# A change to a kernel

A Trainium2 kernel in raw Bass. Each change is traced through the code before it is run; then its result is given, and at the end why.

## The inputs

From the reference program:

~~~python
D_MODEL = 2048
BATCH = 1
SEQ = 256
DEPTH = 1
DEC_BATCH = 8
DEC_SEQ = 8
PAST_LEN = 2048
PAGE_SIZE = 128
MIX_WIDTH = D_MODEL
POOL_WIDTH = MIX_WIDTH // 2
POOL_WINDOWS = (2, 4, 8, 16)
POOL_GROUPS = len(POOL_WINDOWS)
POOL_GROUP_DIM = POOL_WIDTH // POOL_GROUPS
POOL_CACHE = max(POOL_WINDOWS) - 1
HG_WIDTH = MIX_WIDTH - POOL_WIDTH
HG_HEAD_DIM = 128
HG_HEADS = HG_WIDTH // HG_HEAD_DIM
CHUNK = 16
D_FF = ((8 * D_MODEL // 3 + 255) // 256) * 256
IN_COLS = POOL_WIDTH + 4 * HG_WIDTH
EPS = 1e-6
kernel_name = "hybrid_pool_hgrn2_decode_step"
_drawn_inputs = setup_inputs
def setup_inputs(seed: int = 0) -> dict:
    key = jax.random.key(seed)
    ks = jax.random.split(key, 20)
    nrm = lambda k, s, sc: jax.random.normal(k, s, jnp.float32) * sc
    return {
        "x_prompt": nrm(ks[0], (BATCH, SEQ, D_MODEL), 1.0),
        "x_sample": nrm(ks[1], (DEC_BATCH, DEC_SEQ, D_MODEL), 1.0),
        "cache_pool": nrm(ks[2], (DEPTH, DEC_BATCH, POOL_CACHE, POOL_WIDTH), 1.0),
        "state_hgrn": nrm(ks[3], (DEPTH, DEC_BATCH, HG_HEADS, HG_HEAD_DIM, HG_HEAD_DIM), 0.3),
        "lb_param": nrm(ks[4], (DEPTH + 1, HG_WIDTH), 0.1),
        "norm1": 1.0 + nrm(ks[5], (DEPTH, D_MODEL), 0.02),
        "w_in": nrm(ks[6], (DEPTH, D_MODEL, IN_COLS), D_MODEL ** -0.5),
        "w_pool": nrm(ks[7], (DEPTH, POOL_GROUPS, POOL_GROUP_DIM, POOL_GROUP_DIM), POOL_GROUP_DIM ** -0.5),
        "pool_scale": 1.0 + nrm(ks[8], (DEPTH, POOL_WIDTH), 0.02),
        "hg_norm": 1.0 + nrm(ks[9], (DEPTH, HG_WIDTH), 0.02),
        "w_o": nrm(ks[10], (DEPTH, MIX_WIDTH, D_MODEL), MIX_WIDTH ** -0.5),
        "norm2": 1.0 + nrm(ks[11], (DEPTH, D_MODEL), 0.02),
        "w_gate": nrm(ks[12], (DEPTH, D_MODEL, D_FF), D_MODEL ** -0.5),
        "w_up": nrm(ks[13], (DEPTH, D_MODEL, D_FF), D_MODEL ** -0.5),
        "w_down": nrm(ks[14], (DEPTH, D_FF, D_MODEL), D_FF ** -0.5),
        "norm_f": 1.0 + nrm(ks[15], (D_MODEL,), 0.02),
    }
def setup_inputs(seed=0):
    import zlib
    import numpy as np
    out = dict(_drawn_inputs(seed))
    spreads = {}
    factors = {'pool_scale': 5.481, 'hg_norm': 7.692, 'norm2': 4.665, 'norm_f': 2.739}
    for name, (base, spread) in spreads.items():
        noise = np.random.default_rng([zlib.crc32(name.encode()), seed]).standard_normal(out[name].shape)
        drawn = base * np.exp(spread * noise) if base else spread * noise
        out[name] = __import__('jax').numpy.asarray(drawn.astype(out[name].dtype))
    for name, factor in factors.items():
        out[name] = (out[name] * factor).astype(out[name].dtype)
    return out
~~~

## The kernel

This version passes the check below. Parts that the changes do not touch are left out, as marked.

~~~python
from contextlib import ExitStack
import concourse.bass as bass
from concourse import mybir
F32 = mybir.dt.float32
F32R = mybir.dt.float32r
BF16 = mybir.dt.bfloat16
U32 = mybir.dt.uint32
ALU = mybir.AluOpType
ACT = mybir.ActivationFunctionType
MUL, ADD, SUB = ALU.mult, ALU.add, ALU.subtract
P = 128
D = 2048
KD = D // P
HD = D // 2
TP, NB, TS = 256, 8, 8
NS = NB * TS
HB, HS = NB // 2, NS // 2
N = TP + NS
CH = 128
NC = TP // CH
PW = 1024
# ... lines 22 to 25 left out
HEADS = 8
# ... lines 27 to 31 left out
LP, LS = 7, 3
PARAMS = (("norm1", KD), ("norm2", KD), ("norm_f", KD), ("lb_param", 2 * HEADS),
          ("pool_scale", PW // P), ("hg_norm", HEADS))
C_ID = 0
# ... lines 36 to 39 left out
C_IC = C_BM + NB // 2
C_END = C_IC + NG * 16
# ... lines 42 to 51 stand in the diff
def constant_table(np):
# ... lines 53 to 70 left out
def hybrid_kernel(nc, x_prompt, x_sample, cache_pool, state_hgrn, lb_param, norm1, w_in, w_pool, pool_scale,
# ... lines 72 to 77 left out
    win_v, wo_v = by_rows(w_in[0]), by_rows(w_o[0])
    wg_v, wu_v, wd_v = by_rows(w_gate[0]), by_rows(w_up[0]), by_rows(w_down[0])
    ctx = ExitStack()
    with ctx:
        def keep(name, shape, dt=F32):
            return ctx.enter_context(nc.sbuf_tensor(name, shape, dt))
        def region(stack, tensors):
            return [stack.enter_context(nc.sbuf_tensor(n, s, d)) for n, s, d in tensors]
# ... lines 86 to 88 left out
        def sem(name):
            return ctx.enter_context(nc.semaphore(name))
# ... lines 91 to 101 left out
        ones = keep("ones_mat", [P, P])
        meanc = keep("mean_cols", [P, 2])
# ... lines 104 to 109 stand in the diff
        bp_hi = keep("mp_hi", [P, HEADS, N], F32R)
        bp_lo = keep("mp_lo", [P, HEADS, N], F32R)
# ... lines 112 to 114 left out
        bh_hi = keep("mh_hi", [P, HEADS, N], F32R)
        bh_lo = keep("mh_lo", [P, HEADS, N], F32R)
        xt, = passing([("xt", [P, 3, D], F32)])
# ... lines 118 to 120 left out
        with ExitStack() as st:
            region(st, [("pad_ffn", [P, 10 * N], F32)])
# ... lines 123 to 129 stand in the diff
        km = region(early, [(f"km{l}", [P, CH], F32) for l in range(LP)])
        ks = [kx0[:, TP:N]] + [t[:, :] for t in region(early, [(f"ks{l}", [P, NS], F32) for l in range(1, LS + 1)])]
        junk, = passing([("junk", [P, 1024], BF16)])
        UW = CACHE + TP + NB * (CACHE + TS)
        uu, wa, wb, pooled, tails = passing([
# ... lines 135 to 141 stand in the diff
        k3, v3 = region(late, [("k3", [3 * HS, 2, P], F32R), ("v3", [3 * HS, 2, P], F32R)])
# ... lines 143 to 150 stand in the diff
        zb, (SA, SB, SC, TV, TK, OT) = bank[:2], bank[2:]
        ident = cst[:, C_ID:C_ID + P]
        def pcol(name, i):
            at = 0
            for n, r in PARAMS:
                if n == name:
                    return par[:, bass.ds(i + at, 1)]
                at += r
        raw_loaded = [sem("raw_loaded0"), sem("raw_loaded1")]
        hi_ready, lo_ready, piece_used, unit_read = (sem(n) for n in ("hi_ready", "lo_ready", "piece_used", "unit_read"))
# ... lines 161 to 164 left out
        fill_done, par_t, par_ready, lb_max, lb_exp, lb_ready = (
            sem(n) for n in ("fill_done", "par_t", "par_ready", "lb_max", "lb_exp", "lb_ready"))
        dve_link, newton_step = sem("dve_link"), sem("newton_step")
        ss_ready, rms_std, rms_diag, rms_bcast, rms_ready, stat_mm = (
            sem(n) for n in ("ss_ready", "rms_std", "rms_diag", "rms_bcast", "rms_ready", "stat_mm"))
        xt_t, xres_act, ahi_ready, alo_ready = (
            sem(n) for n in ("xt_t", "xres_act", "ahi_ready", "alo_ready"))
        t_ones, tails_ready, sc_zero, acc_zero, pad_zero, cache_tr, cache_in, win_step, win_ready, fix_ready, pooled_ready = (
            sem(n) for n in ("t_ones", "tails_ready", "sc_zero", "acc_zero", "pad_zero", "cache_tr", "cache_in", "win_step", "win_ready", "fix_ready",
# ... lines 174 to 192 stand in the diff
        x2_scaled, x2_sq, x2_acc, last_sq, y_tr, y_copied, y_rec, y_scaled_a, y_scaled_v = (
            sem(n) for n in ("x2_scaled", "x2_sq", "x2_acc", "last_sq", "y_tr", "y_copied", "y_rec", "y_scaled_a",
                             "y_scaled_v"))
        block = ctx.enter_context(nc.Block())
        def after(eng, semaphore, value):
            if not isinstance(value, int) or value > 0:
                eng.wait_ge(semaphore, value)
# ... lines 200 to 204 left out
        HALF = ((0, 8), (8, 16))
# ... lines 206 to 208 left out
        def blocks_of(ap, level, n):
            return ap[:, 0:n].rearrange("p (m a j) -> p m a j", a=2, j=2 ** level)
        def times(level, n, lo, t0=0):
            m, m0 = n // 2 ** (level + 1), t0 // 2 ** (level + 1)
            return tl[level][:, m0:m0 + m, lo:lo + 2].unsqueeze(3).to_broadcast([P, m, 2, 2 ** level])
# ... lines 214 to 235 left out
        def _(sp):
            def load(n, par_, view, tiles, col):
                after(sp, lo_ready, 2 * n - 2)
                k0, nk = tiles
                sp.dma_start(raw[:, par_, 0:nk * P].rearrange("p (k c) -> p k c", c=P),
                             view[:, bass.ds(k0, nk), bass.ds(col, P)]).then_inc(raw_loaded[par_], 16)
# ... lines 242 to 252 left out
            sp.dma_start(cache_t[:, :], cache_pool[0].rearrange("b t c -> (b t) c")).then_inc(cache_loaded, 16)
            load(2, 0, win_v, (0, KD), 2 * P)
            sp.dma_start(cst[:, C_AI:C_END], consts[:, C_AI:C_END]).then_inc(masks_loaded, 16)
            sp.dma_start(wp[:, :, :, :], w_pool[0].rearrange("g (k p) d -> p g k d", p=P)).then_inc(wp_loaded, 16)
            load(3, 1, win_v, (0, KD), 3 * P)
# ... lines 258 to 274 stand in the diff
            with sp.Fori(0, BLOCKS) as b:
                with sp.Fori(0, KB) as j:
# ... lines 277 to 289 left out
        def _(pe):
            def unit(n, par_, rhs, halves=HALF, between=(None, None), tile_wait=None,
# ... lines 292 to 320 left out
            def token_stats(out_bank, parts, which, signal):
                for i, (t0, t1) in enumerate(((0, P), (P, TP), (TP, N))):
                    for src in parts:
                        last = pe.matmul(out_bank[0:t1 - t0, i:i + 1], src[:, t0:t1], meanc[:, which:which + 1],
                                         start=src is parts[0], stop=src is parts[-1])
                last.then_inc(signal, 1)
            def to_all(out_bank, signal):
                pe.matmul(out_bank[:, 0:TP].rearrange("p (c t) -> p c t", c=2)[:, 0, :], ones[:, :], dg[:, 0:P],
                          start=True, stop=True)
                pe.matmul(out_bank[:, P:TP], ones[:, :], dg[:, P:TP], start=True, stop=True)
                pe.matmul(out_bank[:, TP:N], ones[0:NS, :], dg[0:NS, TP:N], start=True, stop=True).then_inc(signal, 1)
# ... lines 332 to 404 left out
            def rec_scores(r, n):
# ... lines 406 to 416 left out
                def level(bk, at, l):
                    return pe.matmul(bk[:, at:at + P].rearrange("p (m j) -> p m j", j=2 ** l),
                                     km[l][:, :], right_half(qr[l][:, 0:TP], l), start=True, stop=True)
                for l in range(4, LP):
# ... lines 421 to 428 stand in the diff
                last.then_inc(sc_mm, 1)
                for l in range(4):
                    last = level(SB, l * P, l)
# ... lines 432 to 447 stand in the diff
                pe.wait_ge(sc_put, PUTS * r + LP - 4)
                for c in range(NC):
# ... lines 450 to 493 stand in the diff
                if k >= HEADS:
                    pe.wait_ge(gm_hi, k - HEADS + 1)
                    pe.wait_ge(gm_lo, k - HEADS + 1)
            unit(O0, 0, m_rhs, tile_wait=m_tile)
# ... lines 498 to 553 left out
        def _(act):
            def split_hi(n, par_, halves=HALF):
                act.wait_ge(raw_loaded[par_], 8 * (n - par_) + 16)
                for p, tiles in enumerate(halves):
                    hi_piece(n, par_, p, tiles)
# ... lines 559 to 625 left out
            for g in range(NG):
# ... lines 627 to 631 left out
                    state_copy(g - 1)
# ... lines 633 to 652 stand in the diff
                act.activation(kt[:, 0:2, :], TK[:, 0:TP].rearrange("p (c v) -> p c v", c=2), ACT.Copy)
# ... lines 654 to 657 left out
                for i in range(2):
                    rows = slice(i * HS, (i + 1) * HS)
                    act.activation(vt[rows, 2, :], TV[rows, TP + i * P:TP + (i + 1) * P], ACT.Copy)
                act.activation(v3[:, :, :], TV[0:3 * HS, TP:TP + 2 * P].rearrange("p (i v) -> p i v", i=2), ACT.Copy)\
# ... lines 662 to 670 stand in the diff
                act.dma_start(s0[:, :, :], state_hgrn[0, :, bass.ds(h, 1), :, :].rearrange("b o k v -> k (b o) v"))\
                   .then_inc(s0_loaded, 16)
            def rec_stores(r):
                act.wait_ge(s2_ready, r + 1)
                act.dma_start(hgrn_prompt[0, 0, bass.ds(r, 1), :, :].rearrange("o k v -> k (o v)"), s2[:, :])\
                   .then_inc(s2_stored, 16)
# ... lines 677 to 726 stand in the diff
            act.wait_ge(st_copied, NG)
            act.dma_start(pool_sample[0].rearrange("b t c -> (b t) c"), st_s[:, :]).then_inc(out_done, 16)
            act.dma_start(pool_prompt[0, 0], st_p[:, :]).then_inc(out_done, 16)
# ... lines 730 to 757 stand in the diff
                act.activation(a_hi[:, j, :], x1[:, j, :], ACT.Copy, scale=pcol("norm2", j)).then_inc(h2_hi, 1)
# ... lines 759 to 843 left out
        def _(dve):
# ... lines 845 to 849 left out
            def split_lo(n, par_, halves=HALF):
                for p, tiles in enumerate(halves):
                    lo_piece(n, par_, p, tiles)
# ... lines 853 to 859 left out
            def scaled(n, par_, out):
                done(n)
                return dve.tensor_tensor(out, zb[par_][:, 0:N], rbc[:, :], MUL)
# ... lines 863 to 868 left out
            def split_rest(out_lo, src, out_hi):
                return dve.tensor_tensor(out_lo, src, out_hi.bitcast(F32), SUB)
# ... lines 871 to 876 stand in the diff
            dve.tensor_copy(par[:, 0:KD], TK[:, 0:KD]).then_inc(par_ready, 1)
            dve.wait_ge(par_ready, 1)
            def lower_bound_max():
# ... lines 880 to 883 left out
                rows = par[:, lb0:lb0 + 2 * HEADS].rearrange("p (r h) -> p r h", r=2)
                link(dve.tensor_tensor(lbt[:, 0, :], rows[:, 0, :], rows[:, 1, :], ALU.max))
                dve.tensor_tensor(lbt[:, 1, :], rows[:, 0, :], lbt[:, 0, :], SUB)
                dve.tensor_tensor(lbt[:, 2, :], rows[:, 1, :], lbt[:, 0, :], SUB).then_inc(lb_max, 1)
            def lower_bound():
                dve.wait_ge(lb_exp, 1)
# ... lines 890 to 896 stand in the diff
                if k % 2 == 1:
# ... lines 898 to 900 left out
                src = (x1[:, k, :], bk[:, 0:N])[k % 2]
# ... lines 902 to 922 left out
            def diagonals(src, signal):
                dve.tensor_tensor(dg[:, 0:TP].rearrange("p (c t) -> p c t", c=2),
                                  ident.unsqueeze(1).to_broadcast([P, 2, P]),
                                  stat[:, src:src + 2].unsqueeze(2).to_broadcast([P, 2, P]), MUL)
                dve.tensor_scalar(dg[0:NS, TP:N], ident[0:NS, 0:NS], stat[0:NS, src + 2:src + 3], None, MUL)\
                   .then_inc(signal, 1)
# ... lines 929 to 990 left out
            def products(h):
# ... lines 992 to 994 left out
                for l in range(LP):
                    if l:
                        dve.wait_ge(prod_ready, LP * h + l)
                    m = (N if l < LS else TP) // 2 ** (l + 1)
                    dve.tensor_tensor(tl[l + 1][:, 0:m // 2, 1:3], prod_in(l, 1), prod_in(l, 2), MUL)\
                       .then_inc(prod_ready, 1)
            def queries(h):
# ... lines 1002 to 1014 stand in the diff
            def rec_scores(r):
# ... lines 1016 to 1038 left out
            def rec_sample_lo(r):
                for rows, t3, bk, ready, signal in ((slice(2 * HS, 3 * HS), v3, TV, vt_ready, v3_lo),
                                                    (slice(HS, 2 * HS), k3, TK, kt_ready, k3_lo)):
                    dve.wait_ge(ready, r + 1)
                    split_rest(t3[rows, :, :], bk[rows, TP:TP + 2 * P].rearrange("p (i v) -> p i v", i=2),
                               t3[rows, :, :]).then_inc(signal, 1)
            def rec_state(r):
# ... lines 1046 to 1051 left out
            def rec_sample_state(r):
                dve.wait_ge(sn_mm, r + 1)
                dve.wait_ge(sdec_ready, r + 1)
                for i, bk in enumerate((SA, SB)):
# ... lines 1056 to 1130 stand in the diff
            pool_means(NG - 1)
            dve.wait_ge(t_ones, 1)
# ... lines 1133 to 1162 stand in the diff
                    split_lo(O0 + 1 + j, 1 - k)
                    done(O0 + j)
                    dve.tensor_tensor(x1[:, j, :], x1[:, j, :], zb[k][:, 0:N], ADD).then_inc(unit_read, 1)
# ... lines 1166 to 1168 left out
            def ffn(b, first, final):
# ... lines 1170 to 1177 left out
                def pair(j, halves):
                    n = n0 + 2 * j
                    split_lo(n + 1, 1)
                    scaled(n, 0, zg[:, :]).then_inc(unit_read, 1)
                    split_lo(n + 2, 0, halves)
                    up(n + 1, KB * b + j, j)
# ... lines 1184 to 1191 stand in the diff
                    rms_row(2)
                    scaled(n0, 0, zg[:, :]).then_inc(unit_read, 1)
# ... lines 1194 to 1240 left out
        def _(pool):
# ... lines 1242 to 1281 left out
            def keys(h):
# ... lines 1283 to 1291 left out
                for l in range(LP):
# ... lines 1293 to 1310 left out
                    if l < LS:
# ... lines 1312 to 1357 stand in the diff
                pool.wait_ge(unit_read, O0 + j + 1)
                pool.tensor_tensor(sq[:, :], x1[:, j, :], x1[:, j, :], MUL).then_inc(x1_sq, 1)
                pool.wait_ge(x1_sq, j + 1)
                pool.tensor_tensor(acc[:, :], acc[:, :], sq[:, :], ADD).then_inc(x1_acc, 1)
# ... lines 1362 to 1391 left out
~~~

## The check

Each version is built for the chip and then run in the instruction-level simulator with its race detector on. The run must end, and the outputs must be finite and agree with the reference within bounds. A version can fail by a data race, a semaphore race, a deadlock, NaN or inf, wrong values, a read of memory that it has not written, or a refusal by the build. The simulator fills memory that was never written with NaN and refuses most reads of bytes that still belong to an earlier tile.

## Change 1, to the kernel above

~~~diff
--- before.py
+++ after.py
@@ -42,10 +42,10 @@
 U0 = 0
 H0 = PW // P
 EARLY = 5
-W2 = H0 + 6
-W7 = W2 + 4 * EARLY
-G0 = W7 + 3
+L0 = H0 + 4 * EARLY
+G0 = L0 + 3 * (HEADS - EARLY)
 O0 = G0 + HEADS - EARLY
+QSTEP = 40
 F0 = O0 + KD
 PER_BLOCK = 2 * KB + KD
 PUTS = LP + LS + 2
@@ -104,6 +104,7 @@
         rbc = keep("rms_bc", [P, N])
         stat = keep("stat", [P, 12])
         lbt = keep("lb_tmp", [P, 6, HEADS])
+        oss = keep("o_square_sums", [P, 3])
         epst = keep("eps_col", [P, 1])
         warm = keep("sqrt_warm", [P, 2])
         h_hi, h_lo = passing([("h_hi", [P, KB, N], F32R), ("h_lo", [P, KB, N], F32R)])
@@ -123,7 +124,7 @@
             yt, = region(st, [("yt", [P, 3, D], F32)])
         early = ExitStack()
         zf, = region(early, [("zf", [P, N], F32)])
-        zq, sgm, qq = region(early, [(n, [P, N], F32) for n in ("zq", "sgm", "qq")])
+        zq, ga = region(early, [(n, [P, N], F32) for n in ("zq", "ga")])
         tl = region(early, [(f"t{l}", [P, (N if l <= LS else TP) // 2 ** (l + 1), 4], F32) for l in range(LP + 1)])
         qr = region(early, [(f"qr{l}", [P, N if l <= LS else TP], F32) for l in range(LP + 1)])
         kx0, kp = region(early, [("kx0", [P, N], F32), ("kp", [P, TP], F32)])
@@ -135,7 +136,9 @@
             ("uu", [P, 2, 2, UW], F32), ("wa", [P, 2, UW], F32), ("wb", [P, 2, UW], F32), ("pooled", [P, 2, N], F32),
             ("tails", [P, 2, NB * CACHE + CACHE], F32)])
         late = ExitStack()
-        vv, osb, on = region(late, [(n, [P, N], F32) for n in ("vv", "osb", "on")])
+        vv, = region(late, [("vv", [P, N], F32)])
+        onb, = region(late, [("onb", [P, 2, N], F32)])
+        tm, qm = region(late, [("tm", [P, 3, P], F32), ("qm", [P, NB * QSTEP], F32)])
         vt, kt = region(late, [("vt", [P, 3, P], F32), ("kt", [P, 2, P], F32)])
         sc, scs = region(late, [("sc", [P, NC, CH], F32), ("scs", [NS, NS], F32)])
         s0, sn = region(late, [("s0", [P, NB, P], F32), ("sn", [P, NB, P], F32)])
@@ -143,8 +146,6 @@
         vm, = region(late, [("vm", [3 * HS, 2, HB, P], F32R)])
         s1, s2, dg = region(late, [("s1", [P, P], F32), ("s2", [P, P], F32), ("dg", [P, N], F32)])
         k_rep = dg
-        osq = dg
-        go = on
         late.close()
         early.close()
         bank = [ctx.enter_context(nc.psum_tensor(f"bank{i}", [P, 512], F32)) for i in range(8)]
@@ -174,19 +175,18 @@
                              "pooled_ready"))
         pool_mm, mp_hi_s, mp_lo_s, st_tr, st_copied, out_done = (
             sem(n) for n in ("pool_mm", "mp_hi_s", "mp_lo_s", "st_tr", "st_copied", "out_done"))
-        zf_sig, f_ready, prod_ready, zq_sig, q_ready, qr_ready, kx_ready, km_ready = (
-            sem(n) for n in ("zf_sig", "f_ready", "prod_ready", "zq_sig", "q_ready",
-                             "qr_ready", "kx_ready", "km_ready"))
+        zf_tanh, f_ready, prod_ready, q_ready, qr_ready, qm_ready, kx_ready, km_ready = (
+            sem(n) for n in ("zf_tanh", "f_ready", "prod_ready", "q_ready", "qr_ready", "qm_ready", "kx_ready",
+                             "km_ready"))
         v_tr, k_tr, vt_ready, kt_ready, vm_ready, sc_mm, sc_put, put_go = (
             sem(n) for n in ("v_tr", "k_tr", "vt_ready", "kt_ready", "vm_ready", "sc_mm", "sc_put", "put_go"))
         v_thrice, k_thrice, v3_lo, k3_lo = (sem(n) for n in ("v_thrice", "k_thrice", "v3_lo", "k3_lo"))
         st_mm, s1_ready, s2_ready, s2_stored, sdec_ready, sn_mm, sn_ready, sn_stored = (
             sem(n) for n in ("st_mm", "s1_ready", "s2_ready", "s2_stored", "sdec_ready", "sn_mm", "sn_ready", "sn_stored"))
-        o_mm, o_read, ostat_mm, ostd, orec, odiag, obc_mm, on_ready, mh_hi_s, mh_lo_s = (
-            sem(n) for n in ("o_mm", "o_read", "ostat_mm", "ostd", "orec", "odiag", "obc_mm", "on_ready", "mh_hi_s",
-                             "mh_lo_s"))
-        g_sig, g_act, osum, gated, gm_hi, gm_lo = (
-            sem(n) for n in ("g_sig", "g_act", "osum", "gated", "gm_hi", "gm_lo"))
+        o_mm, o_squared, o_std, o_rec, o_scaled, o_back, o_kept = (
+            sem(n) for n in ("o_mm", "o_squared", "o_std", "o_rec", "o_scaled", "o_back", "o_kept"))
+        g_act, gated, gm_hi, gm_lo, oss_fill, qm_zero = (
+            sem(n) for n in ("g_act", "gated", "gm_hi", "gm_lo", "oss_fill", "qm_zero"))
         x1_sq, x1_acc, h2_hi, h2_lo = (sem(n) for n in ("x1_sq", "x1_acc", "h2_hi", "h2_lo"))
         gate_act, hid_ready, hid_hi, hid_lo = (
             sem(n) for n in ("gate_act", "hid_ready", "hid_hi", "hid_lo"))
@@ -258,17 +258,16 @@
             with sp.Fori(2, (H0 // 2)) as i:
                 for k in range(2):
                     load(2 * i + k, k, win_v, (0, KD), (2 * i + k) * P)
-            for h in range(2):
+            with sp.Fori(0, EARLY) as h:
+                for j, part in enumerate((2, 1, 3, 4)):
+                    load(H0 + 4 * h + j, j % 2, win_v, (0, KD), part * PW + h * P)
+            for h in range(EARLY, HEADS):
                 for j, part in enumerate((2, 1, 3)):
-                    load(H0 + 3 * h + j, (3 * h + j) % 2, win_v, (0, KD), part * PW + h * P)
-            with sp.Fori(0, EARLY) as i:
-                load(W2 + 4 * i, 0, win_v, (0, KD), 4 * PW + i * P)
-                for j, part in enumerate((2, 1, 3)):
-                    load(W2 + 4 * i + 1 + j, 1 - j % 2, win_v, (0, KD), part * PW + (i + 2) * P)
-            for j, part in enumerate((2, 1, 3)):
-                load(W7 + j, j % 2, win_v, (0, KD), part * PW + (HEADS - 1) * P)
+                    n = L0 + 3 * (h - EARLY) + j
+                    load(n, n % 2, win_v, (0, KD), part * PW + h * P)
             for g in range(EARLY, HEADS):
-                load(G0 + g - EARLY, 1 - (g - EARLY) % 2, win_v, (0, KD), 4 * PW + g * P)
+                n = G0 + g - EARLY
+                load(n, n % 2, win_v, (0, KD), 4 * PW + g * P)
             with sp.Fori(0, KD // 2) as i:
                 for k in range(2):
                     load(O0 + 2 * i + k, k, wo_v, (0, KD), (2 * i + k) * P)
@@ -421,8 +420,8 @@
                     last = level(SC, (l - 4) * P, l)
                 last.then_inc(sc_mm, 1)
                 for c, own in enumerate((kx0[:, 0:CH], kx0[:, CH:TP])):
-                    pe.matmul(SA[:, c * CH:(c + 1) * CH], own, qq[:, c * CH:(c + 1) * CH], start=True, stop=True)
-                last = pe.matmul(SA[0:NS, TP:N], ks[0], qq[:, TP:N], start=True, stop=True)
+                    pe.matmul(SA[:, c * CH:(c + 1) * CH], own, zq[:, c * CH:(c + 1) * CH], start=True, stop=True)
+                last = pe.matmul(SA[0:NS, TP:N], ks[0], zq[:, TP:N], start=True, stop=True)
                 for l in range(LS):
                     last = pe.matmul(SA[0:NS, N + 32 * l:N + 32 * l + 32].rearrange("p (m j) -> p m j", j=2 ** l),
                                      ks[l], right_half(qr[l][:, TP:N], l), start=True, stop=True)
@@ -432,16 +431,18 @@
                 last.then_inc(sc_mm, 1)
                 pe.wait_ge(unit_read, n)
                 pe.wait_ge(v_thrice, r + 1)
-                after(pe, ostd, r)
                 pe.transpose(TV[:, 0:P], vv[:, 0:P], ident)
                 pe.transpose(TV[:, P:TP], vv[:, P:TP], ident)
                 sample_thrice(TV, v_rep).then_inc(v_tr, 1)
             def rec_s0(r):
                 pe.wait_ge(s0_loaded, 16 * (r + 1))
-                after(pe, on_ready, r)
-                for b in range(NB):
-                    t = slice(TP + b * TS, TP + (b + 1) * TS)
-                    pe.matmul(OT[:, t], s0[:, b, :], qr[LS][:, t], start=(b == 0), stop=False)
+                pe.wait_ge(qm_ready, r + 1)
+                out = OT[:, TP:TP + P]
+                for i in range(HB):
+                    for j in range(2):
+                        b = HB * j + i
+                        at = QSTEP * b - TS * i
+                        pe.matmul(out[j * HS:(j + 1) * HS, :], qm[:, at:at + HS], s0[:, b, :], start=(i == 0), stop=False)
             def rec_state(r):
                 pe.wait_ge(vt_ready, r + 1)
                 pe.wait_ge(kt_ready, r + 1)
@@ -450,44 +451,57 @@
                     last = pe.matmul(SC[:, c * P:(c + 1) * P], kt[:, c, :], vt[:, c, :], start=True, stop=True)
                 last.then_inc(st_mm, 1)
             def rec_out(r):
-                rec_s0(r)
+                if isinstance(r, int) and r > EARLY:
+                    pe.wait_ge(o_kept, r - EARLY)
+                else:
+                    after(pe, gated, r)
                 pe.wait_ge(s1_ready, r + 1)
                 pe.wait_ge(sc_put, PUTS * (r + 1))
-                pe.matmul(OT[:, 0:CH], vt[:, 0, :], sc[:, 0, :], start=False, stop=False)
-                pe.matmul(OT[:, CH:TP], vt[:, 1, :], sc[:, 1, :], start=False, stop=False)
-                pe.matmul(OT[:, CH:TP], s1[:, :], qr[LP][:, CH:TP], start=False, stop=False)
-                pe.matmul(OT[:, TP:N], vt[0:NS, 2, :], scs[:, :], start=False, stop=True).then_inc(o_mm, 1)
+                pe.matmul(OT[:, 0:P], sc[:, 0, :], vt[:, 0, :], start=True, stop=True)
+                pe.matmul(OT[:, P:TP], sc[:, 1, :], vt[:, 1, :], start=True, stop=False)
+                pe.matmul(OT[:, P:TP], qr[LP][:, CH:TP], s1[:, :], start=False, stop=True)
+                rec_s0(r)
+                pe.matmul(OT[0:NS, TP:TP + P], scs[:, :], vt[0:NS, 2, :], start=False, stop=True).then_inc(o_mm, 1)
                 pe.wait_ge(vm_ready, r + 1)
                 pe.wait_ge(k3_lo, r + 1)
                 for i, bk in enumerate((SA, SB)):
                     last = pe.matmul(bk[:, :].rearrange("p (b v) -> p b v", v=P), k3[:, i, :], vm[:, i, :, :],
                                      start=True, stop=True)
                 last.then_inc(sn_mm, 1)
-            def rec_stat(r):
-                pe.wait_ge(o_read, 2 * (r + 1))
-                token_stats(TV, (osq,), 1, ostat_mm)
-            def rec_bcast(r):
-                pe.wait_ge(odiag, r + 1)
-                to_all(OT, obc_mm)
-            def window(n, par_, r, count):
+            def rec_back(r):
+                pe.wait_ge(o_scaled, r + 1)
+                pe.transpose(OT[:, 0:P], tm[:, 0, :], ident)
+                pe.transpose(OT[:, P:TP], tm[:, 1, :], ident)
+                pe.transpose(OT[:, TP:N], tm[0:NS, 2, :], ident[0:NS, 0:NS]).then_inc(o_back, 1)
+            def scored(n, par_, r):
                 unit(n, par_, a_rhs, between=(lambda: rec_scores(r, n), lambda: rec_state(r)))
-                unit(n + 1, 1 - par_, a_rhs, between=(lambda: rec_out(r), lambda: rec_stat(r)))
-                unit(n + 2, par_, a_rhs, between=(None, lambda: rec_bcast(r)))
-                if count == 4:
-                    unit(n + 3, 1 - par_, a_rhs)
+            def put_out(n, par_, r):
+                unit(n, par_, a_rhs, between=(lambda: rec_out(r), None))
+            def turned_back(n, par_, r):
+                unit(n, par_, a_rhs, between=(None, lambda: rec_back(r)))
             unit(H0, 0, a_rhs, between=(lambda: pool_states(NG - 1), None))
             unit(H0 + 1, 1, a_rhs)
             unit(H0 + 2, 0, a_rhs, between=(lambda: pool_product(NG - 1), None))
-            window(H0 + 3, 1, 0, 3)
-            with pe.Fori(0, EARLY) as i:
-                window(W2 + 4 * i, 0, i + 1, 4)
-            window(W7, 0, HEADS - 2, 3)
-            def last_bcast(k):
-                if k == HEADS:
-                    rec_bcast(HEADS - 1)
-            unit(G0, 1, a_rhs, between=(lambda: rec_scores(HEADS - 1, G0), lambda: rec_state(HEADS - 1)))
-            unit(G0 + 1, 0, a_rhs, between=(lambda: rec_out(HEADS - 1), lambda: rec_stat(HEADS - 1)))
-            unit(G0 + 2, 1, a_rhs, after_tile=last_bcast)
+            scored(H0 + 3, 1, 0)
+            with pe.Fori(0, EARLY - 1) as i:
+                put_out(H0 + 4 * i + 4, 0, i)
+                turned_back(H0 + 4 * i + 5, 1, i)
+                unit(H0 + 4 * i + 6, 0, a_rhs)
+                scored(H0 + 4 * i + 7, 1, i + 1)
+            put_out(L0, 0, EARLY - 1)
+            turned_back(L0 + 1, 1, EARLY - 1)
+            unit(L0 + 2, 0, a_rhs)
+            for r in range(EARLY, HEADS - 1):
+                n = L0 + 3 * (r - EARLY) + 3
+                scored(n, n % 2, r)
+                put_out(n + 1, (n + 1) % 2, r)
+                turned_back(n + 2, n % 2, r)
+            scored(G0, 1, HEADS - 1)
+            put_out(G0 + 1, 0, HEADS - 1)
+            def last_back(k):
+                if k == 12:
+                    rec_back(HEADS - 1)
+            unit(G0 + 2, 1, a_rhs, after_tile=last_back)
             def m_tile(k):
                 if k == 0:
                     pe.wait_ge(mp_lo_s, HEADS)
@@ -633,20 +647,21 @@
                 split_hi(U0 + 2 * g + 2, 0)
                 if g >= 1:
                     pool_hi(g - 1)
-            def forget(h, n, gates=0):
+            def forget(h, n):
                 act.wait_ge(unit_read, n + 1)
-                after(act, q_ready, h)
-                after(act, g_act, gates)
-                act.activation(sgm[:, :], zf[:, :], ACT.Sigmoid).then_inc(zf_sig, 1)
+                act.activation(zf[:, :], zf[:, :], ACT.Tanh, scale=0.5).then_inc(zf_tanh, 1)
                 after(act, kx_ready, (LP + 1) * h)
                 after(act, qr_ready, (LP + 1) * h)
-                act.wait_ge(zf_sig, h + 1)
-                act.activation(tl[0][:, :, 1:3], sgm[:, :].rearrange("p (m a) -> p m a", a=2), ACT.Identity,
-                               bias=lbt[:, 4, bass.ds(h, 1)], scale=lbt[:, 5, bass.ds(h, 1)]).then_inc(f_ready, 1)
-            def sigmoid_q(h, n):
+                act.wait_ge(zf_tanh, h + 1)
+                act.activation(tl[0][:, :, 1:3], zf[:, :].rearrange("p (m a) -> p m a", a=2), ACT.Identity,
+                               bias=lbt[:, 3, bass.ds(h, 1)], scale=lbt[:, 5, bass.ds(h, 1)]).then_inc(f_ready, 1)
+            def silu_q(h, n):
                 act.wait_ge(unit_read, n + 1)
-                act.wait_ge(f_ready, h + 1)
-                act.activation(sgm[:, :], zq[:, :], ACT.Sigmoid).then_inc(zq_sig, 1)
+                act.activation(zq[:, :], zq[:, :], ACT.Silu).then_inc(q_ready, 1)
+            def silu_g(g, n):
+                act.wait_ge(unit_read, n + 1)
+                after(act, gm_lo, g)
+                act.activation(ga[:, :], zf[:, :], ACT.Silu).then_inc(g_act, 1)
             def rec_tokens(r):
                 act.wait_ge(k_tr, r + 1)
                 after(act, sn_mm, r)
@@ -662,9 +677,23 @@
                    .then_inc(vt_ready, 1)
             def rec_squares(r):
                 act.wait_ge(o_mm, r + 1)
-                after(act, on_ready, r)
-                act.activation(osq[:, :], OT[:, 0:N], ACT.Square).then_inc(o_read, 1)
-                act.activation(osb[:, :], OT[:, 0:N], ACT.Copy).then_inc(o_read, 1)
+                after(act, o_back, r)
+                for i in range(3):
+                    rows = P if i < 2 else NS
+                    last = act.activation(tm[0:rows, i, :], OT[0:rows, i * P:(i + 1) * P], ACT.Square,
+                                          accum_out=oss[0:rows, i:i + 1])
+                last.then_inc(o_squared, 1)
+                act.wait_ge(o_squared, r + 1)
+                after(act, o_rec, r)
+                act.activation(stat[:, 6:9], oss[:, :], ACT.Identity, bias=epst[:, 0:1], scale=1.0 / P)
+                act.activation(stat[:, 0:3], oss[:, :], ACT.Sqrt, bias=epst[:, 0:1], scale=1.0 / P).then_inc(o_std, 1)
+            def rec_scale(r):
+                act.wait_ge(newton_step, 4 * (r + 2))
+                for i in range(3):
+                    rows = P if i < 2 else NS
+                    last = act.activation(tm[0:rows, i, :], OT[0:rows, i * P:(i + 1) * P], ACT.Copy,
+                                          scale=stat[0:rows, 3 + i:4 + i])
+                last.then_inc(o_scaled, 1)
             def load_s0(h):
                 act.wait_ge(o_mm, h)
                 act.wait_ge(sdec_ready, h)
@@ -677,50 +706,34 @@
                 act.wait_ge(sn_ready, r + 1)
                 act.dma_start(hgrn_sample[0, :, bass.ds(r, 1), :, :].rearrange("b o k v -> k (b o) v"), sn[:, :, :])\
                    .then_inc(sn_stored, 16)
-            def rec_std(r):
-                act.wait_ge(ostat_mm, r + 1)
-                after(act, odiag, r)
-                act.activation(stat[:, 6:8], TV[:, 0:2], ACT.Identity, bias=epst[:, 0:1])
-                act.activation(stat[0:NS, 8:9], TV[0:NS, 2:3], ACT.Identity, bias=epst[0:NS, 0:1])
-                act.activation(stat[:, 0:2], TV[:, 0:2], ACT.Sqrt, bias=epst[:, 0:1])
-                act.activation(stat[0:NS, 2:3], TV[0:NS, 2:3], ACT.Sqrt, bias=epst[0:NS, 0:1]).then_inc(ostd, 1)
-            def rec_hi(r):
-                act.wait_ge(on_ready, r + 1)
-                act.activation(bh_hi[:, r, :], on[:, :], ACT.Copy).then_inc(mh_hi_s, 1)
-            def gate_sigmoid(h, n, head):
-                act.wait_ge(unit_read, n + 1)
-                act.wait_ge(q_ready, head + 1)
-                act.activation(sgm[:, :], zf[:, :], ACT.Sigmoid).then_inc(g_sig, 1)
             def gate_split(h):
                 act.wait_ge(gated, h + 1)
-                act.activation(bh_hi[:, h, :], go[:, :], ACT.Copy).then_inc(gm_hi, 1)
-            def window(n, par_, h, r):
-                split_hi(n + 1, 1 - par_)
-                rec_tokens(r)
-                forget(h, n)
-                split_hi(n + 2, par_)
+                act.activation(bh_hi[:, h, :], ga[:, :], ACT.Copy).then_inc(gm_hi, 1)
+            def turn(n, h, r):
+                split_hi(n + 1, 1)
+                silu_g(r, n - 1)
                 rec_squares(r)
                 load_s0(h)
                 rec_stores(r)
-                sigmoid_q(h, n + 1)
-                split_hi(n + 3, 1 - par_)
-                rec_std(r)
-                rec_hi(r)
-            def gate_window(n, g, h, r):
-                split_hi(n + 1, 1)
+                forget(h, n)
+                split_hi(n + 2, 0)
+                rec_scale(r)
+                silu_q(h, n + 1)
+                split_hi(n + 3, 1)
+                gate_split(r)
+                split_hi(n + 4, 0)
+            def short_turn(n, h, r):
+                a = n % 2
+                split_hi(n + 1, 1 - a)
                 rec_tokens(r)
-                gate_sigmoid(g, n, r)
-                split_hi(n + 2, 0)
-                gate_split(g)
+                forget(h, n)
+                split_hi(n + 2, a)
                 rec_squares(r)
                 load_s0(h)
                 rec_stores(r)
-                forget(h, n + 1, g + 1)
-                split_hi(n + 3, 1)
-                rec_std(r)
-                sigmoid_q(h, n + 2)
-                split_hi(n + 4, 0)
-                rec_hi(r)
+                silu_q(h, n + 1)
+                split_hi(n + 3, 1 - a)
+                rec_scale(r)
             split_hi(H0 + 1, 1)
             tail_copy(NG - 1)
             state_copy(NG - 1)
@@ -730,28 +743,43 @@
             act.wait_ge(t_ones, 1)
             forget(0, H0)
             split_hi(H0 + 2, 0)
-            sigmoid_q(0, H0 + 1)
+            silu_q(0, H0 + 1)
             split_hi(H0 + 3, 1)
             pool_hi(NG - 1)
             act.wait_ge(sc_zero, 1)
             act.dma_start(s0[:, :, :], state_hgrn[0, :, 0, :, :].rearrange("b k v -> k b v")).then_inc(s0_loaded, 16)
-            window(H0 + 3, 1, 1, 0)
-            with act.Fori(0, EARLY) as i:
-                gate_window(W2 + 4 * i, i, i + 2, i + 1)
-            window(W7, 0, HEADS - 1, HEADS - 2)
+            split_hi(H0 + 4, 0)
+            rec_tokens(0)
+            with act.Fori(0, EARLY - 1) as i:
+                turn(H0 + 4 * i + 4, i + 1, i)
+                rec_tokens(i + 1)
             act.wait_ge(out_done, 32)
+            n = L0
+            split_hi(n + 1, 1)
+            silu_g(EARLY - 1, n - 1)
+            rec_squares(EARLY - 1)
+            load_s0(EARLY)
+            rec_stores(EARLY - 1)
+            forget(EARLY, n)
+            split_hi(n + 2, 0)
+            rec_scale(EARLY - 1)
+            silu_q(EARLY, n + 1)
+            split_hi(n + 3, 1)
+            gate_split(EARLY - 1)
+            short_turn(L0 + 3, EARLY + 1, EARLY)
+            short_turn(L0 + 6, EARLY + 2, EARLY + 1)
             split_hi(G0 + 1, 0)
             rec_tokens(HEADS - 1)
-            gate_sigmoid(EARLY, G0, HEADS - 1)
+            silu_g(EARLY, G0)
             split_hi(G0 + 2, 1)
             gate_split(EARLY)
             rec_squares(HEADS - 1)
             rec_stores(HEADS - 1)
-            gate_sigmoid(EARLY + 1, G0 + 1, HEADS - 1)
+            silu_g(EARLY + 1, G0 + 1)
             split_hi(O0, 0)
             gate_split(EARLY + 1)
-            rec_std(HEADS - 1)
-            gate_sigmoid(EARLY + 2, G0 + 2, HEADS - 1)
+            rec_scale(HEADS - 1)
+            silu_g(EARLY + 2, G0 + 2)
             gate_split(EARLY + 2)
             def h2_part(j):
                 act.wait_ge(unit_read, O0 + j + 1)
@@ -871,6 +899,7 @@
             dve.memset(ones[:, :], 1.0).then_inc(fill_done, 1)
             dve.memset(meanc[:, 0:1], 1.0 / D)
             dve.memset(meanc[:, 1:2], 1.0 / P)
+            dve.memset(oss[:, :], 1.0)
             dve.memset(epst[:, :], EPS).then_inc(fill_done, 1)
             dve.memset(stat[:, :], 0.5).then_inc(fill_done, 1)
             dve.wait_ge(par_t, 1)
@@ -890,7 +919,8 @@
                 link(dve.tensor_tensor(lbt[:, 3, :], lbt[:, 1, :], lbt[:, 2, :], ADD))
                 link(dve.reciprocal(lbt[:, 0, :], lbt[:, 3, :]))
                 link(dve.tensor_tensor(lbt[:, 4, :], lbt[:, 1, :], lbt[:, 0, :], MUL))
-                dve.tensor_scalar(lbt[:, 5, :], lbt[:, 4, :], -1.0, 1.0, MUL, ADD).then_inc(lb_ready, 1)
+                dve.tensor_scalar(lbt[:, 5, :], lbt[:, 4, :], -0.5, 0.5, MUL, ADD)
+                dve.tensor_scalar(lbt[:, 3, :], lbt[:, 4, :], 0.5, 0.5, MUL, ADD).then_inc(lb_ready, 1)
             for k in range(KD):
                 bk = (SA, SB, SC, TV)[k % 4]
                 dve.wait_ge(ahi_ready, k + 1)
@@ -1002,13 +1032,17 @@
                 dve.wait_ge(q_ready, h + 1)
                 after(dve, o_mm, h)
                 dve.tensor_tensor(qr[0][:, :].rearrange("p (m a) -> p m a", a=2),
-                                  qq[:, :].rearrange("p (m a) -> p m a", a=2), tl[0][:, :, 1:3], MUL)\
+                                  zq[:, :].rearrange("p (m a) -> p m a", a=2), tl[0][:, :, 1:3], MUL)\
                    .then_inc(qr_ready, 1)
                 for l in range(LP):
-                    n = N if l < LS else TP
+                    n = N if l < LS - 1 else TP
                     dve.wait_ge(qr_ready, (LP + 1) * h + l + 1)
+                    if l == LS - 1:
+                        dve.tensor_tensor(qm[:, :].rearrange("p (b t) -> p b t", t=QSTEP)[:, :, 0:TS]
+                                          .rearrange("p b (a j) -> p b a j", a=2),
+                                          blocks_of(qr[l][:, TP:N], l, NS), times(l, NS, 0, TP), MUL).then_inc(qm_ready, 1)
                     dve.tensor_tensor(blocks_of(qr[l + 1], l, n), blocks_of(qr[l], l, n), times(l, n, 0), MUL)\
-                       .then_inc(qr_ready, 1)
+                        .then_inc(qr_ready, 1)
             def mask(col, n, l, rows=P):
                 m = cst[0:rows, col:col + n].bitcast(U32)
                 return m.rearrange("p (m j) -> p m j", j=2 ** l)
@@ -1056,75 +1090,51 @@
                     part = sn[:, 4 * i:4 * i + 4, :]
                     last = dve.tensor_tensor(part, part, bk[:, :].rearrange("p (b v) -> p b v", v=P), ADD)
                 last.then_inc(sn_ready, 1)
-            def rec_rms(r):
-                dve.wait_ge(ostd, r + 1)
-                after(dve, obc_mm, r)
-                dve.reciprocal(stat[:, 3:6], stat[:, 0:3]).then_inc(orec, 1)
-                dve.wait_ge(orec, r + 1)
+            def rec_newton(r):
+                dve.wait_ge(o_std, r + 1)
+                after(dve, o_scaled, r)
+                dve.reciprocal(stat[:, 3:6], stat[:, 0:3]).then_inc(o_rec, 1)
+                dve.wait_ge(o_rec, r + 1)
                 newtons[0] = 4 * (r + 1)
                 newton(stat[:, 3:6], stat[:, 6:9], stat[:, 9:12])
-                diagonals(3, odiag)
-            def rec_norm(r):
-                dve.wait_ge(obc_mm, r + 1)
-                after(dve, mh_hi_s, r)
-                dve.scalar_tensor_tensor(out=on[:, :], in0=osb[:, :], scalar=pcol("hg_norm", r), in1=OT[:, 0:N],
-                                         op0=MUL, op1=MUL).then_inc(on_ready, 1)
-            def rec_lo(r):
-                dve.wait_ge(mh_hi_s, r + 1)
-                split_rest(bh_lo[:, r, :], on[:, :], bh_hi[:, r, :]).then_inc(mh_lo_s, 1)
-            def gate_read(n, par_):
-                scaled(n, par_, zf[:, :]).then_inc(unit_read, 1)
-            def gate_apply(h):
-                after(dve, gm_lo, h)
-                dve.tensor_tensor(go[:, :], bh_hi[:, h, :].bitcast(F32), bh_lo[:, h, :].bitcast(F32), ADD)\
-                   .then_inc(osum, 1)
-                dve.wait_ge(osum, h + 1)
-                gate_product(h)
-            def gate_product(h):
-                dve.wait_ge(g_act, h + 1)
-                dve.tensor_tensor(go[:, :], go[:, :], zq[:, :], MUL).then_inc(gated, 1)
-                dve.wait_ge(gm_hi, h + 1)
-                split_rest(bh_lo[:, h, :], go[:, :], bh_hi[:, h, :]).then_inc(gm_lo, 1)
+            def rec_gate(r, src):
+                dve.wait_ge(g_act, r + 1)
+                dve.scalar_tensor_tensor(out=ga[:, :], in0=src, scalar=pcol("hg_norm", r), in1=ga[:, :],
+                                         op0=MUL, op1=MUL).then_inc(gated, 1)
+            def gate_lo(r):
+                dve.wait_ge(gm_hi, r + 1)
+                split_rest(bh_lo[:, r, :], ga[:, :], bh_hi[:, r, :]).then_inc(gm_lo, 1)
             def values(n, par_):
                 done(n)
                 out, src = thrice(v_rep, zb[par_][:, TP:N])
                 dve.tensor_tensor(out, src, thrice(v_rep, rbc[:, TP:N])[1], MUL).then_inc(v_thrice, 1)
                 turned(n, par_).then_inc(unit_read, 1)
-            def window(n, par_, h, r):
+            def first_part(n, par_, r):
+                split_lo(n + 1, 1 - par_)
+                rec_sample_state(r)
+                dve.wait_ge(g_act, r + 1)
+                scaled(n, par_, zf[:, :]).then_inc(unit_read, 1)
+            def second_part(n, par_, h, r):
+                split_lo(n + 1, 1 - par_)
+                products(h)
+                rec_newton(r)
+                scaled(n, par_, zq[:, :]).then_inc(unit_read, 1)
+            def third_part(n, par_, h, r):
+                split_lo(n + 1, 1 - par_)
+                dve.wait_ge(o_back, r + 1)
+                rec_gate(r, OT[:, 0:N])
+                queries(h)
+                gate_lo(r)
+                values(n, par_)
+            def scores_part(n, par_, r):
                 split_lo(n + 1, 1 - par_)
                 rec_scores(r)
                 rec_sample_lo(r)
                 scaled(n, par_, zf[:, :]).then_inc(unit_read, 1)
                 rec_state(r)
-                split_lo(n + 2, par_)
-                rec_sample_state(r)
-                products(h)
-                scaled(n + 1, 1 - par_, zq[:, :]).then_inc(unit_read, 1)
-                split_lo(n + 3, 1 - par_)
-                rec_rms(r)
-                queries(h)
-                values(n + 2, par_)
-                rec_norm(r)
-                rec_lo(r)
-            def gate_window(n, g, h, r):
-                split_lo(n + 1, 1)
-                rec_scores(r)
-                rec_sample_lo(r)
-                gate_read(n, 0)
-                rec_state(r)
-                split_lo(n + 2, 0)
-                gate_apply(g)
-                rec_sample_state(r)
-                scaled(n + 1, 1, zf[:, :]).then_inc(unit_read, 1)
-                split_lo(n + 3, 1)
-                products(h)
-                rec_rms(r)
-                scaled(n + 2, 0, zq[:, :]).then_inc(unit_read, 1)
-                split_lo(n + 4, 0)
-                queries(h)
-                rec_norm(r)
-                rec_lo(r)
-                values(n + 3, 1)
+            def keep_out(r):
+                dve.wait_ge(o_back, r + 1)
+                dve.tensor_copy(onb[:, r - EARLY, :], OT[:, 0:N]).then_inc(o_kept, 1)
             split_lo(H0 + 1, 1)
             scaled(H0, 0, zf[:, :]).then_inc(unit_read, 1)
             split_lo(H0 + 2, 0)
@@ -1133,30 +1143,48 @@
             products(0)
             scaled(H0 + 1, 1, zq[:, :]).then_inc(unit_read, 1)
             split_lo(H0 + 3, 1)
-            queries(0)
             pool_lo(NG - 1)
             dve.wait_ge(sc_zero, 1)
+            queries(0)
             values(H0 + 2, 0)
-            window(H0 + 3, 1, 1, 0)
-            with dve.Fori(0, EARLY) as i:
-                gate_window(W2 + 4 * i, i, i + 2, i + 1)
-            window(W7, 0, HEADS - 1, HEADS - 2)
-            split_lo(G0 + 1, 0)
-            rec_scores(HEADS - 1)
-            rec_sample_lo(HEADS - 1)
-            gate_read(G0, 1)
-            rec_state(HEADS - 1)
+            scores_part(H0 + 3, 1, 0)
+            with dve.Fori(0, EARLY - 1) as i:
+                first_part(H0 + 4 * i + 4, 0, i)
+                second_part(H0 + 4 * i + 5, 1, i + 1, i)
+                third_part(H0 + 4 * i + 6, 0, i + 1, i)
+                scores_part(H0 + 4 * i + 7, 1, i + 1)
+            first_part(L0, 0, EARLY - 1)
+            second_part(L0 + 1, 1, EARLY, EARLY - 1)
+            third_part(L0 + 2, 0, EARLY, EARLY - 1)
+            for r in range(EARLY, HEADS - 1):
+                n = L0 + 3 * (r - EARLY) + 3
+                a = n % 2
+                if r > EARLY:
+                    keep_out(r - 1)
+                scores_part(n, a, r)
+                split_lo(n + 2, a)
+                rec_sample_state(r)
+                products(r + 1)
+                scaled(n + 1, 1 - a, zq[:, :]).then_inc(unit_read, 1)
+                split_lo(n + 3, 1 - a)
+                rec_newton(r)
+                queries(r + 1)
+                values(n + 2, a)
+            keep_out(HEADS - 2)
+            scores_part(G0, 1, HEADS - 1)
             split_lo(G0 + 2, 1)
-            gate_apply(EARLY)
+            rec_gate(EARLY, onb[:, 0, :])
             rec_sample_state(HEADS - 1)
-            gate_read(G0 + 1, 0)
+            gate_lo(EARLY)
+            scaled(G0 + 1, 0, zf[:, :]).then_inc(unit_read, 1)
             split_lo(O0, 0)
-            gate_apply(EARLY + 1)
-            rec_rms(HEADS - 1)
-            gate_read(G0 + 2, 1)
-            rec_norm(HEADS - 1)
-            dve.wait_ge(on_ready, HEADS)
-            gate_product(HEADS - 1)
+            rec_gate(EARLY + 1, onb[:, 1, :])
+            rec_newton(HEADS - 1)
+            gate_lo(EARLY + 1)
+            scaled(G0 + 2, 1, zf[:, :]).then_inc(unit_read, 1)
+            dve.wait_ge(o_back, HEADS)
+            rec_gate(EARLY + 2, OT[:, 0:N])
+            gate_lo(EARLY + 2)
             with dve.Fori(0, KD // 2) as i:
                 for k in range(2):
                     j = 2 * i + k
@@ -1184,8 +1212,8 @@
                 if first:
                     split_lo(n0 + 1, 1)
                     dve.wait_ge(rms_std, 2)
-                    dve.reciprocal(stat[:, 3:6], stat[:, 0:3]).then_inc(orec, 1)
-                    dve.wait_ge(orec, HEADS + 1)
+                    dve.reciprocal(stat[:, 3:6], stat[:, 0:3]).then_inc(o_rec, 1)
+                    dve.wait_ge(o_rec, HEADS + 1)
                     newtons[0] = 4 * (HEADS + 1)
                     newton(stat[:, 3:6], stat[:, 6:9], stat[:, 9:12])
                     diagonals(3, rms_diag)
@@ -1312,46 +1340,32 @@
                         last = pool.tensor_tensor(blocks_of(ks[l + 1], l, NS), blocks_of(ks[l], l, NS),
                                                   times(l, NS, 2, TP), MUL)
                     last.then_inc(kx_ready, 1)
-            def query(h):
-                pool.wait_ge(zq_sig, h + 1)
-                pool.tensor_tensor(qq[:, :], zq[:, :], sgm[:, :], MUL).then_inc(q_ready, 1)
             def key_copies(h):
                 pool.wait_ge(kx_ready, (LP + 1) * (h + 1))
-                after(pool, obc_mm, h)
+                after(pool, k_tr, h)
                 out, src = thrice(k_rep, ks[LS])
                 one = ones[:, 0:2].unsqueeze(2).unsqueeze(3).to_broadcast([P, 2, 3, HS])
                 pool.tensor_tensor(out, src, one, MUL).then_inc(k_thrice, 1)
-            def gate(h):
-                pool.wait_ge(g_sig, h + 1)
-                pool.tensor_tensor(zq[:, :], zf[:, :], sgm[:, :], MUL).then_inc(g_act, 1)
-            def window(h, r):
-                rec_sample(r)
-                keys(h)
-                query(h)
-                key_copies(h)
             pool.wait_ge(fill_done, 3)
             pool.wait_ge(masks_loaded, 16)
             keys(0)
-            query(0)
             key_copies(0)
             pool.wait_ge(pooled_ready, NG)
             pool.wait_ge(st_tr, NG)
             pool.wait_ge(pool_mm, 2 * NG)
             pool.memset(sc[:, :, :], 0.0)
+            pool.memset(qm[:, :], 0.0)
             pool.memset(scs[:, :], 0.0).then_inc(sc_zero, 1)
-            window(1, 0)
-            with pool.Fori(0, EARLY) as i:
-                rec_sample(i + 1)
-                gate(i)
-                keys(i + 2)
-                query(i + 2)
-                key_copies(i + 2)
-            window(HEADS - 1, HEADS - 2)
-            rec_sample(HEADS - 1)
+            rec_sample(0)
+            with pool.Fori(1, EARLY) as h:
+                keys(h)
+                key_copies(h)
+                rec_sample(h)
             for h in range(EARLY, HEADS):
-                gate(h)
+                keys(h)
+                key_copies(h)
+                rec_sample(h)
             pool.wait_ge(gm_lo, HEADS)
-            pool.wait_ge(mh_lo_s, HEADS - 1)
             pool.memset(acc[:, :], 0.0).then_inc(acc_zero, 1)
             pool.wait_ge(acc_zero, 1)
             with pool.Fori(0, KD) as j:
~~~

### Trace

1. Hunks in order.
 - Constants: W2, W7 replaced by L0 = 8+20 = 28; G0 = 28+9 = 37; O0 = 40; QSTEP = 40.
 - SBUF: adds `oss`, `ga`, `onb`, `tm`, `qm`; drops `sgm`, `qq`, `osb`, `on`, `osq`, `go`.
 - Semaphores: `zf_tanh`, `qm_ready`, `o_squared`, `o_std`, `o_rec`, `o_scaled`, `o_back`, `o_kept` replace older ones; `oss_fill`, `qm_zero` are declared.
 - sp: loads in order f, q, v, gate for heads 0–4, then f, q, v for 5–7, then gates 5–7.
 - pe: scores take `zq`; OT holds tokens on partitions; `rec_back` transposes; the schedule changes.
 - act: Tanh and Silu, squares with `accum_out`, `rec_scale`, new turns.
 - dve: `oss` memset, lbt rows 3 and 5, `qm` in `queries`, `rec_newton`, `rec_gate`, `keep_out`, new schedule.
 - pool: `query` and `gate` removed, `qm` memset, loop rewritten.

2. Unit numbers and parities. Head h<5 uses units 8+4h..11+4h, parities 0,1,0,1. The pe loop i=0..3 covers 12..27; L0 covers 28,29,30; r=5 takes 31,32,33 with `n % 2`=1; r=6 takes 34,35,36; G0=37,38,39 have parities 1,0,1; O0=40 is even. The act calls: turn i=3 has n=24 and ends with `split_hi(n + 4, 0)` = 28; then 29,30,31; `short_turn(31)` gives 32,33,34; `short_turn(34)` gives 35,36,37; then 38,39,40. The dve `split_lo` calls give the same sequence. Each unit is loaded, split, multiplied and read once.

3. `qm` geometry. Block b=4j+i sits at 40b = 160j+40i. The operand starts at `QSTEP * b - TS * i` = 160j+32i and has 32 columns. For i=0..3 the block lies at offset 0, 8, 16, 24 of its window; windows [0,32), [32,64), [64,96), [96,128) hold only their own block. The largest end is 160+128=288, inside 320. So sample b reaches row 32j+8i = 8b of the output. The zeros elsewhere come from the pool memset. The write view is [P,8,2,4], and `blocks_of(qr[2][:, TP:N], 2, 64)` and `times(2, 64, 0, 256)` are [P,8,2,4] too.

4. Are the zeros ordered before the writes? Pool memsets `sc`, `qm`, then `scs` with `sc_zero`. The Trainium skill's GPSIMD page says that consecutive Pool instructions are no barrier between cores, but each core takes its queue in order and completion needs all eight cores, so the completed `scs` memset implies that every core finished `qm`. dve waits `sc_zero` before `queries(0)`, and pe waits `qm_ready`. The unused `qm_zero` leaves nothing open. Moving the wait up causes no cycle: pool needs `pool_mm`, `st_tr` and `pooled_ready`, none of which needs `queries(0)`.

5. Do the groups in bank OT destroy each other? `OT[:, 0:P]` is one complete matmul. `OT[:, P:TP]` starts, then adds the s1 product. Only then does `rec_s0` start: i=0 for j=0 in quadrant 0 and for j=1 in quadrant 1. The Trainium skill's PSUM page gives the zero region as bank × quadrants written, so j=1's start leaves quadrant 0's bits alone. Products i=1..3 add, and `scs` with start=False covers partitions 0–63, whose bits are set in those columns. Clearing bits leaves the finished data of columns 0–255. Orientation: sc[s,t] as lhsT and vt[s,v] as rhs give [t,v]; qr as lhsT and s1 as rhs also give [t,v]. Correct.

6. OT reuse. Squares and `rec_scale` on act read OT; `o_scaled` then releases the transposes; `o_back` releases dve. `rec_out(r)` waits `gated` ≥ r for r ≤ 5, and `o_kept` ≥ 1 and 2 for r=6 and 7. `keep_out(5)` and `keep_out(6)` give these counts and fill onb[0] and onb[1]. Head 7 is read straight from OT after `o_back` 8. No two engines share the bank at one time.

7. The statistics. Do rows 64–127 of the third column hold anything? `dve.memset(oss[:, :], 1.0)` covers them, and the `fill_done` increment follows on the same engine. Act waits `o_squared` before it reads `oss`. stat[6:9] is rewritten only after `o_back` ≥ r, hence after the previous Newton. `reciprocal` waits `o_scaled` ≥ r. `rec_scale` waits 4(r+2); base 4(r+1) plus four steps per call agrees with the base of 4 after norm1 and with 4(HEADS+1) later. The body of `newton` is left out.

8. `tm`: squares at r wait `o_back` ≥ r, so the earlier transposes have read it. `rec_scale` follows through o_squared, o_std and newton_step. The sample part uses rows 0–63 in both the write and the transpose.

9. Gate values. f = lb+(1-lb)·sigmoid(x) = (0.5+0.5lb)+(0.5-0.5lb)·tanh(x/2). Row 3 is 0.5lb+0.5 and row 5 is -0.5lb+0.5. Row 3's old reader, the reciprocal, is linked before. Correct.

10. `zf` reuse. First part: `dve.wait_ge(g_act, r + 1)` precedes the f write. In the gate write at unit 11+4(i+1), `queries` has waited `q_ready`, which act increments after `forget` read `zf`. For units 38 and 39, `rec_gate(5)` and `rec_gate(6)` waited g_act 6 and 7. `zq`: pe's scores read it; the next `scaled` into `zq` follows dve's `rec_scores`, whose waits are left out but which consumes those scores. `ga`: `silu_g(g)` waits gm_lo ≥ g, which `gate_lo` raises after its wait on `gate_split`'s gm_hi.

11. Removed `after(pe, ostd, r)` on TV. Who guards TV now? Its stats use is gone; `rec_out(r-1)` waited `k3_lo`, which dve raises after its read of TV, and `rec_state` waited vt_ready. `k_rep` (dg) lost its stats uses too, and `k_tr` ≥ h protects it from the next copy.

12. Is there a deadlock in a turn? Act: split 13, silu_g(0), squares (o_mm 1), load, stores, forget (unit 12 read), split 14, scale, silu_q, split 15, gate_split, split 16. pe: `rec_out` in unit 12, `rec_back` in unit 13. dve: first part needs sn_mm from unit 12; second part gives newton_step after products; third part needs o_back, raises gated before `gate_lo` waits gm_hi. Each wait points to earlier work.
 The tail: `rec_back(7)` sits at tile 12 of unit 39 and needs `rec_scale(7)` after `split_hi(O0, 0)`. The former code waited at tile 8 of that unit on work behind the same split, so O0's pieces do not need unit 39's second half. gate_split(6) needs rec_gate(6), which needs g_act 7, already issued. No cycle.

13. Space. Early shrinks by 320 floats; late grows by 704: net +384 floats, 1536 bytes, plus `oss`. The total cannot be formed. Counting early: 960+1260+2304+576+896+192 = 6188 floats, so `junk` and `uu` now start about there. `xt` has 3·2048 = 6144 floats. If both start at one base, the early region still clears it by at least 44 floats. `dg` moves up to about 12652, above the pool tensors' end near 10738, so `key_copies(0)` still misses them. The lines between `xt` and the pad are left out.

14. Legality. `rec_gate` takes one PSUM input. Matmuls write at partitions 0 and 32 with 32 columns. `ACT.Copy` with an AP scale already stands in the code. Tanh and Silu are ScalarE functions.

15. No fault follows from the printed lines. The riskiest new access is the windowed read of `qm` into OT's quadrants, closed by `pe.wait_ge(qm_ready, r + 1)` and the per-quadrant start. What remains open are left-out bodies (`newton`, `products`) and the tight overlay near `xt`. The forecast is a pass.

Verdict before the run: it passes the check (chance of passing: 73 in 100).

### Result

The version passed the check.

## Why change 1 passed

A near version failed with a data race:

~~~text
RaceCondition: Single-core race (core 0)
WRITE(junk) without proper synchronization with prior op WRITE(xt) that updates x_loaded12 to 16, but this WRITE only waited on x_loaded12 >= 0. The prior op is SDMA packets on HWDGE queue of SP (qSPDynamicHW) engines 0,1,2,3,4,5,6,7,8,9,10,11,12,13,14,15 (#6 on engine 0).
Prior Instruction I-58 :  SP DMACopy out=[dt.float32@xt_set+5120:[[6144, 64], [1, 1024]]] in=[dt.float32@in_x_sample_set+1024:[[2048, 64], [1, 1024]]] queue=qSPDynamicHW mode=Copy oob_is_err=True cce_op=AluOpType.bypass single_packet=False ant_dge_precooked=False  update:S[x_loaded12]+=16
[cut]
~~~

From that version to this one:

~~~diff
--- before.py
+++ after.py
@@ -125,5 +125,5 @@
         early = ExitStack()
         zf, = region(early, [("zf", [P, N], F32)])
-        zq, = region(early, [("zq", [P, N], F32)])
+        zq, ga = region(early, [(n, [P, N], F32) for n in ("zq", "ga")])
         tl = region(early, [(f"t{l}", [P, (N if l <= LS else TP) // 2 ** (l + 1), 4], F32) for l in range(LP + 1)])
         qr = region(early, [(f"qr{l}", [P, N if l <= LS else TP], F32) for l in range(LP + 1)])
@@ -137,5 +137,5 @@
             ("tails", [P, 2, NB * CACHE + CACHE], F32)])
         late = ExitStack()
-        vv, ga = region(late, [(n, [P, N], F32) for n in ("vv", "ga")])
+        vv, = region(late, [("vv", [P, N], F32)])
         onb, = region(late, [("onb", [P, 2, N], F32)])
         tm, qm = region(late, [("tm", [P, 3, P], F32), ("qm", [P, NB * QSTEP], F32)])
~~~

The near version broke in the SBUF overlay, not in the new matmuls. `junk`, obtained through `passing`, follows the `early` tensors, and the message shows that `xt` occupies the same low region; the shared base itself stands in left-out lines.

`xt` takes 3·2048 = 6144 floats per partition. Here `early` adds up to 960+1260+2304+576+896+192 = 6188 floats, so with equal bases `junk` starts at least 44 floats (176 bytes) past `xt`. The line that keeps this is `zq, ga = region(early, [(n, [P, N], F32) for n in ("zq", "ga")])`.

The near version kept `ga` in `late`. Its `early` is 320 floats shorter, 5868, so `junk` would begin about 270 floats inside `xt`. Its message fits: I-58 writes `xt` at offset 5120 for 1024 floats, that is 5120 to 6143, and the write of `junk` "only waited on x_loaded12 >= 0".

The rule comes from the message: an overlapping write must be ordered after the DMA's completion, here its count of 16. The Trainium skill's DMA page likewise makes the completion semaphore the only ordering. Before the change, with `zq`, `sgm` and `qq`, `early` came to 6508 floats, clear by at least 364. How the near version would behave on a chip: not run.

The trace in hindsight. The forecast was right. Step 13 decided it: it counted 6188 against 6144 and found a gap of at least 44 floats. Step 15, however, named the windowed read of `qm` as the riskiest access and left the overlay open, where the near version actually failed.

Step 13's equal base rested on left-out lines. The near version's race makes it likely, since 5868 falls inside I-58's range and 6188 does not. Steps 7, 10 and 12 rested partly on left-out bodies (`newton`, the waits of `rec_scores`, and the pieces behind `split_hi(O0, 0)`). The pass settles these for the simulator only.

To carry over. When tensors are removed from or moved between stacked SBUF regions, recompute where each following overlaid tensor starts, and check that its first writer waits for any DMA into the bytes it now covers.
